# A change to a kernel

A Trainium2 kernel in Tile. Each change is traced through the code before it is run; then its result is given, and at the end why.

## The inputs

From the reference program:

~~~python
D_MODEL = 2048
BATCH = 1
SEQ = 512
DEPTH = 1
HEAD_DIM = 128
SB_HEADS = 8
DSA_HEADS = 8
IDX_HEADS = 16
IDX_DIM = 64
TOPK_MAX = 256
D_FF = 5632
CONV_WIDTH = 3
Q_BLOCK = 128
ROPE_THETA = 10000.0
NORM_EPS = 1e-6
N_MOD = 6
SB_WIDTH = SB_HEADS * HEAD_DIM
DSA_WIDTH = DSA_HEADS * HEAD_DIM
IDX_Q_WIDTH = IDX_HEADS * IDX_DIM
IN_SPLIT_SIZES = (SB_WIDTH, SB_WIDTH, SB_WIDTH, DSA_WIDTH, DSA_WIDTH, DSA_WIDTH,
                  IDX_Q_WIDTH, IDX_DIM, IDX_HEADS, D_MODEL, D_MODEL)
IN_WIDTH = 3 * SB_WIDTH + 3 * DSA_WIDTH + IDX_Q_WIDTH + IDX_DIM + IDX_HEADS + 2 * D_MODEL
kernel_name = "hybrid_stickbreak_dsa_convffn_adaln"
_drawn_inputs = setup_inputs
def setup_inputs(seed: int = 0) -> dict:
    key = jax.random.key(seed)
    ks = jax.random.split(key, 16)
    f32 = jnp.float32
    def nrm(k, shape, scale):
        return jax.random.normal(k, shape, f32) * scale
    x = nrm(ks[0], (BATCH, SEQ, D_MODEL), 1.0)
    c = nrm(ks[1], (BATCH, D_MODEL), 1.0)
    offset = jax.random.randint(ks[2], (BATCH, 1), 0, 4096, dtype=jnp.int32)
    positions = offset + jnp.arange(SEQ, dtype=jnp.int32)[None, :]
    w_in = nrm(ks[3], (DEPTH, D_MODEL, IN_WIDTH), D_MODEL ** -0.5)
    w_a = nrm(ks[4], (DEPTH, SB_WIDTH, D_MODEL), SB_WIDTH ** -0.5)
    w_b = nrm(ks[5], (DEPTH, DSA_WIDTH, D_MODEL), DSA_WIDTH ** -0.5)
    w_o = nrm(ks[6], (DEPTH, D_MODEL, D_MODEL), D_MODEL ** -0.5)
    w_ada = nrm(ks[7], (DEPTH, D_MODEL, N_MOD * D_MODEL), 0.1 * D_MODEL ** -0.5)
    b_ada = nrm(ks[8], (DEPTH, N_MOD * D_MODEL), 0.01)
    g_mix = 1.0 + nrm(ks[9], (DEPTH, D_MODEL), 0.02)
    g_ffn = 1.0 + nrm(ks[10], (DEPTH, D_MODEL), 0.02)
    w_up = nrm(ks[11], (DEPTH, D_MODEL, 2 * D_FF), D_MODEL ** -0.5)
    conv_w = nrm(ks[12], (DEPTH, CONV_WIDTH, 2 * D_FF), CONV_WIDTH ** -0.5)
    conv_b = nrm(ks[13], (DEPTH, 2 * D_FF), 0.01)
    w_down = nrm(ks[14], (DEPTH, D_FF, D_MODEL), D_FF ** -0.5)
    g_final = 1.0 + nrm(ks[15], (D_MODEL,), 0.02)
    return {"x": x, "c": c, "positions": positions, "w_in": w_in, "w_a": w_a, "w_b": w_b,
            "w_o": w_o, "w_ada": w_ada, "b_ada": b_ada, "g_mix": g_mix, "g_ffn": g_ffn,
            "w_up": w_up, "conv_w": conv_w, "conv_b": conv_b, "w_down": w_down,
            "g_final": g_final}
def setup_inputs(seed=0):
    import zlib
    import numpy as np
    out = dict(_drawn_inputs(seed))
    spreads = {}
    factors = {'b_ada': 3.272, 'g_mix': 3.894, 'g_ffn': 3.973, 'conv_b': 7.941, 'g_final': 2.749}
    for name, (base, spread) in spreads.items():
        noise = np.random.default_rng([zlib.crc32(name.encode()), seed]).standard_normal(out[name].shape)
        drawn = base * np.exp(spread * noise) if base else spread * noise
        out[name] = jnp.asarray(drawn.astype(out[name].dtype))
    for name, factor in factors.items():
        out[name] = (out[name] * factor).astype(out[name].dtype)
    return out
~~~

## The kernel

This version passes the check below. Parts that the changes do not touch are left out, as marked.

~~~python
from contextlib import ExitStack, contextmanager
from fractions import Fraction
import numpy as np
import concourse.bass as bass
import concourse.tile as tile
from concourse import mybir
from concourse._compat import with_exitstack
F32 = mybir.dt.float32
F32R = mybir.dt.float32r
BF16 = mybir.dt.bfloat16
I32 = mybir.dt.int32
AF = mybir.ActivationFunctionType
ALU = mybir.AluOpType
PSUM = bass.MemoryType.PSUM
P = 128
D = 2048
S = 512
KT = D // P
HD = 128
NH = 8
IDXH = 16
IDXD = 64
TOPK = 128
NQB = S // P
FF = 5632
NJ = FF // P
HALF = S // 2
MID = 16
D0, D1, D2 = 6, 2, 4
AT = [0, D0, D0 + MID, D0 + MID + D1, D0 + 2 * MID + D1]
NQ = 7
NU = 3
LAG = 1
K_ORDER = list(range(1, KT, 2)) + list(range(0, KT, 2))
SLOTS = 62
EPS = 1e-6
NEG = -1.0e30
UNSEEN = -3.0e38
TAKEN = -3.3e38
INV_FREQ = [
    1.0, 0.86596435, 0.7498942, 0.64938164, 0.56234133, 0.48696753, 0.4216965, 0.36517414,
    0.31622776, 0.27384198, 0.23713736, 0.2053525, 0.17782794, 0.15399265, 0.13335215, 0.1154782,
    0.1, 0.08659643, 0.074989416, 0.064938165, 0.05623413, 0.048696753, 0.04216965, 0.03651741,
    0.03162278, 0.027384195, 0.023713736, 0.020535251, 0.017782794, 0.015399265, 0.013335215,
    0.01154782, 0.01, 0.008659643, 0.0074989423, 0.0064938166, 0.0056234132, 0.0048696753,
    0.004216965, 0.0036517414, 0.0031622779, 0.0027384197, 0.0023713738, 0.002053525,
    0.0017782794, 0.0015399265, 0.0013335214, 0.001154782, 0.001, 0.00086596434, 0.0007498942,
    0.00064938166, 0.0005623413, 0.0004869675, 0.0004216965, 0.0003651741, 0.0003162278,
    0.00027384196, 0.00023713738, 0.0002053525, 0.00017782794, 0.00015399265, 0.00013335215,
    0.00011547819,
]
FREQ_ORDER = list(range(0, 64, 2)) + list(range(1, 64, 2))
def _turn_parts():
    pi = Fraction(314159265358979323846264338327950288419716939937510, 10**50)
    f = 1 / (2 * pi)
    parts, rest = [], f
    for bits in (14, 26, 38):
        q = Fraction(int(rest * 2**bits), 2**bits)
        parts.append(q)
        rest -= q
    f0, f1, f2 = parts
    return [float(v) for v in (f0, f1, f2, rest, f1 + f2 + rest, f2 + rest, f)]
@with_exitstack
def block_kernel(ctx: ExitStack, tc: tile.TileContext, A: dict, out: bass.AP):
    nc = tc.nc
    sb = ctx.enter_context(tc.tile_pool(name="sb", bufs=1))
    tiny = ctx.enter_context(tc.tile_pool(name="tiny", bufs=1))
    pp = ctx.enter_context(tc.tile_pool(name="pp", bufs=1, space=PSUM))
    dr = ctx.enter_context(tc.tile_pool(name="dr", bufs=1, space=bass.MemoryType.DRAM))
    counter = [0]
    def nm(s):
        counter[0] += 1
        return f"{s}_{counter[0]}"
    def t2k(tag, bufs, dt=F32, w=S):
        return sb.tile([P, w], dt, tag=tag, bufs=bufs, name=nm(tag))
    def slot(dt=F32):
        return t2k("F", SLOTS, dt)
    def acc():
        return pp.tile([P, S], F32, tag="acc", bufs=3, name=nm("acc"))
    def att():
        return pp.tile([P, S], F32, tag="att", bufs=4, name=nm("att"))
    def outs():
        return pp.tile([P, S], F32, tag="outs", bufs=1, name=nm("outs"))
    mm = nc.tensor.matmul
    act = nc.scalar.activation
    tt = nc.vector.tensor_tensor
    ts = nc.vector.tensor_scalar
    stt = nc.vector.scalar_tensor_tensor
    const = sb.tile([P, 5, P], F32, tag="const", name="const")
    ident, ones, negones, negtri, causal = (const[:, i, :] for i in range(5))
    vec = sb.tile([P, 96 + 2 * KT], F32, tag="vec", name="vec")
    nc.scalar.dma_start(vec, A["vecs"])
    b_ada = vec[:, :96]
    g_mix, g_ffn = (vec[:, 96 + i * KT : 96 + (i + 1) * KT] for i in range(2))
    mask = sb.tile([P, 2, P], BF16, tag="mask", name="mask")
    cw = sb.tile([P, 2 * NJ, 4], F32, tag="cw", name="cw")
    eps = tiny.tile([P, 1], F32, tag="eps", name="eps")
    nc.vector.memset(eps, EPS)
    def load(src, w=1024):
        raw = t2k("raw", 8, w=w)
        pins["load"] = nc.sync.dma_start(raw, src)
        return raw
    pins = {}
    def parts(raw, w=1024):
        wh = t2k("wh", 3, F32R, w)
        pins["wh"] = act(wh, raw, AF.Copy)
        wl = t2k("wl", 3, F32R, w)
        pins["wl"] = tt(wl, raw, wh.bitcast(F32), ALU.subtract)
        return wh, wl
    def prep(src, w=1024):
        return parts(load(src, w), w)
    def mm3(ps, lhs, rhs, first, last, check=True):
        (ah, al), (bh, bl) = lhs, rhs
        mm(ps, ah, bh, start=first, stop=False, skip_group_check=not check)
        mm(ps, ah, bl, start=False, stop=False, skip_group_check=not check)
        return mm(ps, al, bh, start=False, stop=last, skip_group_check=not check)
    def cols(w, k, n=P):
        return tuple(x[:, k * n : (k + 1) * n] for x in w)
    def proj(ps, chunks, rhs, per=8):
        if not isinstance(chunks, list):
            chunks = [chunks[c] for c in range(chunks.shape[0])]
        n = len(chunks) * per
        for c, src in enumerate(chunks):
            w = prep(src)
            for k in range(per):
                i = c * per + k
                mm3(ps, cols(w, k), rhs[i], i == 0, i == n - 1)
    def split(src, hi=None, lo=None):
        hi = slot(F32R) if hi is None else hi
        pins["hi"] = act(hi, src, AF.Copy)
        lo = slot(F32R) if lo is None else lo
        tt(lo, src, hi.bitcast(F32), ALU.subtract)
        return hi, lo
    def halves(t):
        return [tuple(x[:, i * HALF : (i + 1) * HALF] for x in t) for i in range(2)]
    def form_t(f, b1, b2):
        t = t2k("sp", 2)
        tt(t[:, :HALF], b1[:, HALF:], b1[:, :HALF], ALU.subtract)
        tt(t[:, HALF:], b2[:, HALF:], t[:, :HALF], ALU.subtract)
        f["T1"], f["T2"] = halves(split(t))
    def form_u(f, b1, b2):
        t = t2k("sp", 2)
        tt(t[:, :HALF], b2[:, HALF:], b1[:, HALF:], ALU.subtract)
        tt(t[:, HALF:], b2[:, :HALF], b1[:, :HALF], ALU.subtract)
        tt(t[:, HALF:], t[:, HALF:], t[:, :HALF], ALU.subtract)
        f["T3"], f["T4"] = halves(split(t))
    shared = {}
    def room(p):
        if p % 2 == 0:
            shared["B11"] = slot(F32R), slot(F32R)
        return tuple(x[:, p % 2 * HALF : (p % 2 + 1) * HALF] for x in shared["B11"])
    def forms(b, first, last):
        out = [{"B11": split(b(2 * p)[:, :HALF], *room(p))} for p in range(first, last)]
        for p in range(first, last):
            form_t(out[p - first], b(2 * p), b(2 * p + 1))
        for p in range(first, last):
            out[p - first]["B21"], out[p - first]["B22"] = halves(split(b(2 * p + 1)))
        for p in range(first, last):
            form_u(out[p - first], b(2 * p), b(2 * p + 1))
        return out
    units = [1]
    def unit(src, f, between=lambda *_: None, late=None):
        n = len(f)
        w = n * P
        bank = (acc, att)[units[0] % 2]
        units[0] += 1
        r1, r2, r3 = (bank()[:, :HALF] for _ in range(3))
        def product(ps, a, name, first, pairs=None):
            for p in pairs or range(n):
                last = mm3(ps, cols(a, p), f[p][name], first and p == 0, p == n - 1, check=False)
            return last
        a11 = load(src[0], w)
        a21 = load(src[2], w)
        a22 = load(src[3], w)
        a12 = load(src[1], w)
        product(r1, parts(a11, w), "B11", True)
        e = t2k("ta", 2)
        p1, p5 = e[:, :HALF], e[:, HALF:]
        act(p1, r1, AF.Copy)
        s = t2k("raw", 8, w=w)
        last_v = tt(s, a21, a22, ALU.add)
        product(r3, parts(s, w), "T1", True)
        last = act(p5, r3, AF.Copy)
        between(0, last, last_v)
        tt(s, s, a11, ALU.subtract)
        product(r2, parts(s, w), "T2", True)
        e = t2k("sp", 2)
        u2, u3 = e[:, :HALF], e[:, HALF:]
        last_v = tt(u2, r2, p1, ALU.add)
        if late:
            c1, c2 = slot(), slot()
            steps = late(c1, c2)
            tt(s, a12, s, ALU.subtract)
            tt(a11, a11, a21, ALU.subtract)
            tt(u3, p1, p5, ALU.add)
            product(r3, parts(s, w), "B22", False)
            b21 = parts(a11, w), parts(a12, w)
            tt(c1[:, HALF:], r3, u2, ALU.add)
            next(steps)
            product(r2, b21[0], "T3", False)
            t4 = parts(a22, w)
            next(steps)
            tt(c2[:, HALF:], r2, u3, ALU.add)
            next(steps)
            product(r1, b21[1], "B21", False)
            act(c1[:, :HALF], r1, AF.Copy)
            next(steps)
            at = n - n // 3 - 1
            with behind(product(r2, t4, "T4", False, range(at))):
                last = next(steps)
            with behind(last):
                product(r2, t4, "T4", False, range(at, n))
            tt(c2[:, :HALF], r2, p1, ALU.add)
            return c1, c2
        product(r1, parts(a12, w), "B21", False)
        c1, c2 = slot(), slot()
        last = act(c1[:, :HALF], r1, AF.Copy)
        between(1, last, last_v)
        tt(a11, a11, a21, ALU.subtract)
        product(r2, parts(a11, w), "T3", False)
        tt(u3, r2, p1, ALU.add)
        tt(c2[:, HALF:], u3, p5, ALU.add)
        tt(a12, a12, s, ALU.subtract)
        product(r3, parts(a12, w), "B22", False)
        tt(c1[:, HALF:], r3, u2, ALU.add)
        product(r2, parts(a22, w), "T4", False)
        tt(c2[:, :HALF], r2, p1, ALU.add)
        return c1, c2
    macc = sb.tile([P, 96, 2], F32, tag="macc", name="macc")
    mod = sb.tile([P, 96], F32, tag="mod", name="mod")
    amp = sb.tile([P, 2, KT], F32, tag="amp", name="amp")
    def ada_half(cb, t, half, tag=("raw", 8)):
        raw = t2k(*tag, w=1024)
        nc.sync.dma_start(raw, A["w_ada"][t * P : (t + 1) * P, half * 1024 : (half + 1) * 1024])
        return stt(raw, raw, 1.0, cb[half], ALU.mult, ALU.mult, accum_out=macc[:, t, half : half + 1])
    @contextmanager
    def behind(*pins):
        with ExitStack() as stack:
            for p in pins:
                stack.enter_context(tc.issue_after(p.ins))
            yield
    def ada_end(a, b):
        o = mod[:, a:b]
        if b - a == 1:
            stt(o, macc[:, a, 0:1], macc[:, a, 1:2], b_ada[:, a:b], ALU.add, ALU.add)
        else:
            tt(o, macc[:, a:b, 0], macc[:, a:b, 1], ALU.add)
            tt(o, o, b_ada[:, a:b], ALU.add)
    def c_spread():
        one = t2k("T", 2)[:1, :P]
        nc.vector.memset(one, 1.0)
        cb = []
        rows = [slot() for _ in range(2)]
        for i, row in enumerate(rows):
            nc.sync.dma_start(row[:1], A["c"][:, i * S : (i + 1) * S])
        cb.extend(t2k("raw", 8, w=1024) for _ in range(2))
        nc.sync.dma_start(cb[1], A["c"][:, 1024:].to_broadcast([P, 1024]))
        for i, row in enumerate(rows):
            ps = acc()
            mm(ps, one, row[:1], start=True, stop=True)
            act(cb[0][:, i * S : (i + 1) * S], ps, AF.Silu)
        act(cb[1], cb[1], AF.Silu)
        return cb
    cb = c_spread()
    c_col = tiny.tile([P, KT], F32, tag="c_col", name="c_col")
    nc.scalar.dma_start(c_col, A["c_col"])
    act(c_col, c_col, AF.Silu)
    def rms(squares, blocks=range(NQB), bank=outs):
        total = bank()
        at = slice(blocks[0] * P, (blocks[-1] + 1) * P)
        for b in blocks:
            for i, t in enumerate(squares):
                mm(total[:, b : b + 1], t[:, b * P : (b + 1) * P], ones[:, :1], start=b == blocks[0] and i == 0,
                   stop=i == len(squares) - 1, skip_group_check=True)
        r = tiny.tile([P, NQB], F32, tag="r", bufs=2, name=nm("r"))
        rb = r[:, blocks[0] : blocks[-1] + 1]
        act(rb, total[:, blocks[0] : blocks[-1] + 1], AF.Sqrt, scale=1.0 / D, bias=eps)
        nc.vector.reciprocal(rb, rb)
        wide = t2k("T", 2)
        for b in blocks:
            ts(wide[:, b * P : (b + 1) * P], ident, r[:, b : b + 1], None, ALU.mult)
        yield
        out = bank()
        mm(out[:, at], ones, wide[:, at], start=True, stop=True)
        yield out
    xt, total = [], None
    qi_ps = [acc() for _ in range(3)] + [att() for _ in range(4)]
    norm = None
    def next_x():
        x = slot()
        nc.sync.dma_start(x, A["x"][len(xt)])
        xt.append(x)
        sq = t2k("w", 2) if total else t2k("T", 2)
        act(sq, x, AF.Square)
        if total:
            tt(total, total, sq, ALU.add)
        return total or sq
    for k in range(KT):
        if k == 6:
            past = t2k("w", 2)[:, :P]
            with behind(pins["load"]):
                nc.sync.dma_start(const, A["consts"][:, :5])
                nc.sync.dma_start(past, A["consts"][:, 5])
            nc.gpsimd.tensor_copy(mask[:, 0, :], ident)
            nc.gpsimd.tensor_copy(mask[:, 1, :], past)
        t = KT + k
        for half in range(2):
            ada_half(cb, t, half, {0: ("wl", 3), 1: ("wh", 3)}.get(k, ("raw", 8)))
        if not k:
            total = next_x()
        x = xt[k]
        if k == KT - 1:
            norm = rms([total])
            next(norm)
        ada_end(t, t + 1)
        stt(amp[:, 0, k : k + 1], mod[:, t : t + 1], 1.0, g_mix[:, k : k + 1], ALU.add, ALU.mult)
        h0 = slot(F32R), slot(F32R)
        act(h0[0], x, AF.Copy, scale=amp[:, 0, k : k + 1])
        stt(h0[1], x, amp[:, 0, k : k + 1], h0[0].bitcast(F32), ALU.mult, ALU.subtract)
        w = prep(A["w_qi"][k], NQ * P)
        for j in range(NQ):
            mm3(qi_ps[j], cols(w, j), h0, k == 0, k == KT - 1)
            if k == KT - 1 and j == 0:
                rstd = t2k("T", 2)
                act(rstd, next(norm), AF.Copy)
        for _ in range(2 if k == 8 else 1):
            if len(xt) < KT:
                total = next_x()
    dram = lambda name, n, w=S: [dr.tile([P, w], F32, tag=f"{name}{i}", name=f"{name}{i}") for i in range(n)]
    save = nc.gpsimd.dma_start
    qid, hd_, vd, rd = dram("qid", 8), dram("hd", KT // 2), dram("vd", 8), dram("rd", 1)[0]
    save(rd, rstd)
    def modulate(x, k, which, h, at=slice(0, S)):
        xn = t2k("w", 2)
        tt(xn[:, at], x[:, at], rstd[:, at], ALU.mult)
        act(h[:, at], xn[:, at], AF.Identity, scale=amp[:, which, k : k + 1],
            bias=mod[:, 48 * which + k : 48 * which + k + 1])
        return h
    def evac(ps, rows=slice(0, P)):
        o = slot()
        act(o[rows], ps[rows], AF.Copy)
        return o
    EARLY = (9,)
    h = []
    f = [{} for _ in range(KT // 2)]
    def forms_late(p):
        form_t(f[p], xt[2 * p], xt[2 * p + 1])
        form_u(f[p], xt[2 * p], xt[2 * p + 1])
    pv = None
    def ada_tile(k):
        last = [ada_half(cb, k, half) for half in range(2)][1]
        ada_end(k, k + 1)
        return last
    ada_tile(0)
    for k in range(KT):
        modulate(xt[k], k, 0, xt[k])
        hi, lo = slot(F32R), slot(F32R)
        act(hi, xt[k], AF.Copy)
        with behind(*([ada_tile(k + 1)] if k + 1 < KT else [])):
            tt(lo, xt[k], hi.bitcast(F32), ALU.subtract)
        h.append((hi, lo))
        w = prep(A["w_va"][k])
        if k == 0:
            for j in range(NQ):
                save(qid[j], evac(qi_ps[j]))
            pv = [outs()] + [acc() for _ in range(3)] + [att() for _ in range(4)]
        if k % 2 == 0:
            save(hd_[k // 2], xt[k])
        for i in range(8):
            mm3(pv[i], cols(h[k], i % 4), cols(w, i // 4, S), k == 0, k == KT - 1)
        if k in EARLY:
            forms_late(EARLY.index(k))
    for i in range(8):
        save(vd[i], evac(pv[i]))
    TN = IDXD + IDXH
    made = list(range(len(EARLY)))
    td_tail = dram("tail", 1)[0]
    ps = acc()
    for c in range(2):
        w = prep(A["w_tail"][c], 8 * TN)
        for k in range(8):
            mm3(ps[:TN], cols(w, k, TN), h[8 * c + k], c + k == 0, c + k == 8)
        forms_late(made[-1] + 1)
        made.append(made[-1] + 1)
    save(td_tail[:TN], evac(ps, slice(0, TN))[:TN])
    xd = dram("xd", 64)
    for j, (src, dst) in enumerate(((A["w_qi7"], qid[7]), (A["w_x0"][0], xd[0]), (A["w_x0"][1], xd[1]))):
        ps = (acc, att)[j % 2]()
        for c in range(2):
            w = prep(src[c])
            for k in range(8):
                i = 8 * c + k
                last = mm3(ps, cols(w, k), h[i], i == 0, i == KT - 1)
                if j == 2 and k % 2:
                    p = i // 2
                    f[p]["B21"], f[p]["B22"] = halves(h[i])
                    f[p]["B11"] = room(p)
                    for o, t in zip(f[p]["B11"], h[i - 1]):
                        act(o, t[:, :HALF], AF.Copy)
            p = len(made)
            if p < KT // 2:
                forms_late(p)
                made.append(p)
        save(dst, evac(ps))
    assert len(made) == KT // 2
    odd = {2 * p + 1: h[2 * p + 1] for p in range(KT // 2)}
    def rope_tables():
        f0, f1, f2, f3, f123, f23, fr = _turn_parts()
        inv = tiny.tile([64, 1], F32, tag="inv", name="inv")
        nc.scalar.dma_start(inv, A["inv_freq"])
        pos = t2k("T", 2, I32)[:64]
        nc.scalar.dma_start(pos, A["positions"].to_broadcast([64, S]))
        turn = [t2k("w", 2)[:64] for _ in range(2)]
        def nearest(o, i, step):
            m = 1.5 * 2.0**23 * step
            ts(o, i, m, m, ALU.add, ALU.subtract)
        for half in range(2):
            at = slice(half * HALF, (half + 1) * HALF)
            q1, q2 = (t[:, at] for t in turn)
            tmp = sb.tile([P, 5 * HALF], F32, tag="soft", name=nm("soft"))[:64]
# ... lines 421 to 458 left out
        TWO_PI = float(np.nextafter(np.float32(2 * np.pi), np.float32(0)))
        q1, q2 = turn
        for n, step in enumerate((64, 32)):
            o = t2k("raw", 8, w=1024)
            for i in range(P // step):
                at = slice(step * i, step * i + step)
                act(o[at, :S], q1[:step], AF.Sin, scale=TWO_PI)
                act(o[at, S:], q2[:step], AF.Sin, scale=TWO_PI if i % 2 else -TWO_PI)
                if i % 2:
                    yield
            save(rope_d[n], o)
    rope_d = dram("rope", 2, 2 * S)
    corr = macc[:, : 2 * NQ, :].rearrange("p (j a) b -> p j (a b)", a=2)
    def shift_queries():
        rows = [t2k(tag, 2) for tag in ("w", "T") for _ in range(2)]
# ... lines 474 to 484 left out
        for j in range(NQ):
            for half in range(2):
                w = sb.tile([P, 1024], F32, tag="soft", name=nm("soft"))
                nc.sync.dma_start(w, A["w_qiT"][j, :, half * 1024 : (half + 1) * 1024])
                for i in range(2):
                    at = w[:, i * S : (i + 1) * S]
                    n = 2 * half + i
                    stt(at, at, 1.0, rows[n], ALU.mult, ALU.mult, accum_out=corr[:, j, n : n + 1])
                yield
        tt(corr[:, :, :2], corr[:, :, :2], corr[:, :, 2:], ALU.add)
        tt(corr[:, :, 0], corr[:, :, 0], corr[:, :, 1], ALU.add)
    def rope_steps(src, dst, cosv, sinv, half, n, a, b):
        tt(a[:n], src[:n], cosv[:n], ALU.mult)
        for i in range(0, n, 2 * half):
            lo, hi = slice(i, i + half), slice(i + half, i + 2 * half)
            act(b[lo], src[hi], AF.Copy)
            act(b[hi], src[lo], AF.Copy)
        yield
        tt(b[:n], b[:n], sinv[:n], ALU.mult)
        for o in dst:
            tt(o, a[:n], b[:n], ALU.add)
    def rope(src, dst, cosv, sinv, half, n=P):
        for _ in rope_steps(src, dst, cosv, sinv, half, n, t2k("ta", 2), t2k("sp", 2)):
            pass
    td_index = dram("index", 9)
    def index_ropes():
# ... lines 511 to 515 left out
        for j in range(9):
            r = t2k("w", 2)
            soft = sb.tile([P, 10 * P], F32, tag="soft", name=nm("soft"))
            tmp = soft[:, :S], soft[:, S : 2 * S]
            if j < 8:
# ... lines 521 to 526 left out
                yield from rope_steps(r, [r], *tabs, 32, P, *tmp)
            else:
                save(r[:TN], td_tail[:TN])
                yield
                yield from rope_steps(r, [r[:64], r[64:]], *tabs, 32, 64, *tmp)
            save(td_index[j], r)
    ada_left = [(t, half) for t in range(32, 80) for half in range(2)]
    def some_ada(n=1, tag=("raw", 8)):
        for _ in range(n):
            if ada_left:
                ada_half(cb, *ada_left.pop(0), tag)
    def beside():
        for task in (rope_tables(), shift_queries(), index_ropes()):
            yield from task
        while True:
            some_ada(1, ("soft", 1))
            yield
    work = beside()
    for u in range(1, 32):
        def between(i, *pins):
            with behind(*pins):
                next(work)
                if i:
                    some_ada()
# ... lines 551 to 555 left out
    def fetch(src, rows=slice(0, P)):
        t = slot()
        save(t[rows], src[rows])
        return t
# ... lines 560 to 564 left out
    def values(g, vs):
        pv = [att() for _ in range(NQB)]
        w = prep(A["w_vb"][g, 0])
        for c in range(8):
            ahead = prep(A["w_vb"][g, c + 1]) if c < 7 else None
            for k in range(2):
                i = 2 * c + k
# ... lines 572 to 578 left out
    def strips(a, b, c):
        return [b[:, 3 * P : 4 * P], c[:, : 2 * P], b[:, : 3 * P], a[:, : 4 * P]]
    def of_soft(soft):
        return soft[:, 6 * P :], soft[:, : 4 * P], soft[:, 4 * P : 6 * P]
    bias = [causal]
    def indexer():
        kiR = split(fetch(td_index[8]))
        tail = fetch(td_tail, slice(0, TN))
        raw = [fetch(td_index[j]) for j in range(2)]
        yield
        wps = outs()
# ... lines 590 to 592 left out
        wi = tiny.tile([P, NQB, IDXH], F32, tag="wi", name="wi")
# ... lines 594 to 596 left out
        def stacked(j, a):
            hi, lo = slice(a * IDXD, (a + 1) * IDXD), slice((1 - a) * IDXD, (2 - a) * IDXD)
            both = slot(F32R)
            act(both[hi], raw[j][hi], AF.Copy)
            tt(both[lo], raw[j][hi], both[hi].bitcast(F32), ALU.subtract)
            return both
        def score(j, a, both):
            for b in range(1, NQB):
# ... lines 605 to 611 left out
                if j + a == 0:
                    last = ts(sc, r[:, :W], weight, None, ALU.mult)
                else:
                    last = stt(sc, r[:, :W], weight, sc, ALU.mult, ALU.add)
            return last
        pair = [stacked(0, a) for a in range(2)]
        yield
        for j in range(8):
            if j + 2 < 8:
                raw.append(fetch(td_index[j + 2]))
            yield score(j, 0, pair[0])
            later = [stacked(j + 1, a) for a in range(2)] if j + 1 < 8 else None
            yield score(j, 1, pair[1])
            pair = later
# ... lines 626 to 629 left out
        for b in range(1, NQB):
            sc = bias[b]
            for i in range(TOPK // 8):
                m8 = tiny.tile([P, 8], F32, tag="m8", bufs=2, name=nm("m8"))
# ... lines 634 to 638 left out
    def run(work, n=1):
        for _ in range(n):
            last = next(work, None)
        return last
# ... lines 643 to 654 left out
    def stick_1(hd):
# ... lines 656 to 659 left out
        soft = sb.tile([P, 10 * P], F32, tag="soft", name=nm("soft"))
# ... lines 661 to 672 left out
    def stick_2(zs, soft):
        for n in (1, 2, 0):
            sp = of_soft(soft)[n]
            last = stt(sp, zs[n][:, : sp.shape[1]], 0.0, sp, ALU.max, ALU.add)
        one, two, three, _ = strips(*of_soft(soft))
        later = t2k("T", 2)
        a, b = later[:, 2 * P : 3 * P], later[:, : 2 * P]
        tt(a, two[:, P:], one, ALU.add)
        tt(b[:, :P], three[:, P : 2 * P], two[:, :P], ALU.add)
        tt(b[:, P:], three[:, 2 * P :], a, ALU.add)
        return (a, b), last
    def stick_3(zs, soft, later):
# ... lines 685 to 691 left out
        ):
            mm(o, negtri if tri else negones, i, start=False, stop=True, skip_group_check=True)
        w = t2k("w", 2), t2k("w", 2), t2k("sp", 2)
        for n in (1, 2, 0):
            W = (S, S, 2 * P)[n]
            act(w[n][:, :W], zs[n][:, :W], AF.Exp)
        return strips(*w)
    def stick_4(hd, w, vs):
        o = outs()
        for i, kb in enumerate((3, 1, 2, 0)):
            mm(o[:, kb * P :], vs[kb][:, hd % 4 * HD : (hd % 4 + 1) * HD], w[NQB - 1 - kb], start=i == 0, stop=i == 3,
               skip_group_check=True)
        ya[hd] = evac(o)
        if hd < 4:
            save(yad[hd], ya[hd])
            ya[hd] = None
# ... lines 708 to 711 left out
    before = None
    fetched = {}
    def fetch_pair(hd):
        if hd < NH:
            fetched[hd] = [fetch(xd[16 + 2 * hd + i]) for i in range(2)]
    def turned(hd):
        pair = fetched.pop(hd)
        fetch_pair(hd + 1)
        for t in pair:
            rope(t, [t], cosT, sinT, 64)
        return pair
    td = dram("td", KT)
    for hd in range(NH):
# ... lines 725 to 727 left out
        if before:
            stick_4(*before, va)
            if hd % 4 == 0:
                va = [fetch(vd[hd + b]) for b in range(NQB)]
        run(fill, 1 if hd < 4 else 2)
        if hd == NH - 1:
            cosT, sinT = (fetch(rope_d[0][:, i * S : (i + 1) * S]) for i in range(2))
# ... lines 735 to 742 left out
        before = hd, stick_3(*state, later)
# ... lines 744 to 750 left out
    def sparse_1(q, k):
        m = tiny.tile([P, NQB], F32, tag="m", bufs=2, name=nm("m"))
        s = tiny.tile([P, NQB], F32, tag="s", bufs=2, name=nm("s"))
        soft = sb.tile([P, 10 * P], F32, tag="soft", name=nm("soft"))
        lg = strips(*(acc() for _ in range(3)))
        p = strips(*of_soft(soft))
        for b in (2, 0, 1, 3):
            W = (b + 1) * P
# ... lines 759 to 766 left out
    def sparse_2(p, s):
        nc.vector.reciprocal(s, s)
        for b in (2, 0, 1, 3):
            last = ts(p[b], p[b], s[:, b : b + 1], None, ALU.mult)
        return last
    def sparse_3(p):
        tps = [acc() for _ in range(3)]
        tp = strips(*tps)
        pT = t2k("w", 2), t2k("T", 2), t2k("T", 2)
        for b in (2, 0, 1, 3):
            for kb in range(b + 1):
                nc.tensor.transpose(tp[b][:, kb * P : (kb + 1) * P], p[b][:, kb * P : (kb + 1) * P], ident)
        for n in (1, 2, 0):
            W = (S, S, 2 * P)[n]
            act(pT[n][:, :W], tps[n][:, :W], AF.Copy)
        return strips(*pT)
    def sparse_4(hd, pT, vs, y):
        o = outs()
        for b in range(NQB):
            for kb in range(b + 1):
                mm(o[:, b * P : (b + 1) * P], vs[kb][:, hd % 4 * HD : (hd % 4 + 1) * HD],
                   pT[b][:, kb * P : (kb + 1) * P], start=kb == 0, stop=kb == b)
        y.append(evac(o))
    def branch_a():
        w = prep(A["w_a"][0])
        g = fetch(xd[32])
        for j in range(KT):
            ahead = (prep(A["w_a"][j + 1]), fetch(xd[34 + 2 * j])) if j + 1 < KT else (None, None)
            ps = att()
            for k in range(NH):
# ... lines 797 to 805 left out
    before = None
# ... lines 807 to 817 left out
        before = hd, sparse_3(p), vb[hd // 4]
# ... lines 819 to 823 left out
    ada_end(32, 48)
    ts(mod[:, 32:48], mod[:, 32:48], 1.0, None, ALU.add)
    y = [split(o) for o in y]
    f = []
    merged = []
    for j in range(KT):
        t = t2k("w", 2)
        save(t, td[j])
        g = fetch(xd[33 + 2 * j])
        merged.append(g)
        ps = acc()
        w = prep(A["w_b"][j])
        for k in range(NH):
            mm3(ps, cols(w, k), y[k], k == 0, k == NH - 1)
        tt(g, ps, g, ALU.mult)
        last = tt(g, g, t, ALU.add)
        if j % 2:
            if j < 12:
                with behind(last):
                    some_ada()
            f += forms(merged.__getitem__, j // 2, j // 2 + 1)
    x1d = [dr.tile([P, S], F32, tag=f"x1d{j}", name=f"x1d{j}") for j in range(KT)]
    x1t = dr.tile([P, NQB, D], F32, tag="x1t", name="x1t")
    x1 = []
    to_turn = []
    def turn():
        if to_turn:
            j, x = to_turn.pop(0)
            ps = outs()
            for b in range(NQB):
                nc.tensor.transpose(ps[:, b * P : (b + 1) * P], x[:, b * P : (b + 1) * P], ident)
            o = slot()
            act(o, ps, AF.Copy)
            save(x1t[:, :, j * P : (j + 1) * P], o.rearrange("p (b f) -> p b f", b=NQB))
    def between(i, *pins):
        turn()
        with behind(*pins):
            if i:
                some_ada()
    def residual(c, j, x, at=slice(0, S)):
        stt(c[:, at], c[:, at], mod[:, 32 + j : 33 + j], x[:, at], ALU.mult, ALU.add)
    sums = []
    L, R = slice(0, HALF), slice(HALF, S)
    def norm_late(c1, c2):
        c, sq = (c1, c2), (t2k("ta", 2), t2k("sp", 2))
        total, rstd = att(), outs()
        wide = t2k("T", 2)
        r = tiny.tile([P, NQB], F32, tag="r", bufs=2, name=nm("r"))
        def add_up(t, blocks, first=False):
            for b in blocks:
                mm(total[:, b : b + 1], t[:, b * P : (b + 1) * P], ones[:, :1], start=first and b == blocks[0],
                   stop=True, skip_group_check=True)
        def tile_of(i, at):
            residual(c[i], KT - 2 + i, xr[i], at)
            act(sq[i][:, at], c[i][:, at], AF.Square)
        def invert(a):
            act(r[:, a : a + 2], total[:, a : a + 2], AF.Sqrt, scale=1.0 / D, bias=eps)
            nc.vector.reciprocal(r[:, a : a + 2], r[:, a : a + 2])
            for b in range(a, a + 2):
                ts(wide[:, b * P : (b + 1) * P], ident, r[:, b : b + 1], None, ALU.mult)
        def spread(at):
            return mm(rstd[:, at], ones, wide[:, at], start=True, stop=True, skip_group_check=True)
        tile_of(0, R)
        yield
        add_up(sums[0], range(NQB), True)
        add_up(sq[0], range(2, 4))
        yield
        tile_of(1, R)
        yield
        add_up(sq[1], range(2, 4))
        invert(2)
        tile_of(0, L)
        yield
        def finish_left():
            tile_of(1, L)
            for i in range(2):
                nc.gpsimd.dma_start(x1d[KT - 2 + i], c[i])
        norm2.extend([rstd, finish_left, lambda: [add_up(t, range(2)) for t in sq] + [invert(0)], lambda: spread(L)])
        yield spread(R)
    norm2 = []
    for u in range(KT // 2):
        xr = []
        for j in (2 * u, 2 * u + 1):
            xr.append(t2k("w", 2))
            nc.gpsimd.dma_start(xr[-1], A["x"][j])
        late = norm_late if u == KT // 2 - 1 else None
        both = sb.tile([P, 10 * P], F32, tag="soft", name=nm("soft"))
        for i, c in enumerate(unit(A["w_o"][u], f, between, late)):
            j = 2 * u + i
            if not late:
                residual(c, j, xr[i])
                nc.gpsimd.dma_start(x1d[j], c)
                to_turn.append((j, c))
                sq = t2k("T", 2) if j == 0 else both[:, i * S : (i + 1) * S]
                act(sq, c, AF.Square)
                if j:
                    nc.gpsimd.dma_start(sums[0], sq, accum_op=ALU.add)
                else:
                    sums.append(sq)
        if u == KT // 2 - 2:
            some_ada(len(ada_left))
            ada_end(48, 80)
            stt(amp[:, 1, :], mod[:, 64:80], 1.0, g_ffn, ALU.add, ALU.mult)
    rstd, finish_left, *left_norm = norm2
    with behind(sig):
        nc.scalar.dma_start(cw, A["conv"])
    yd = [dr.tile([P, 2 * S], F32, tag=f"yd{j}", name=f"yd{j}") for j in range(NJ // 2)]
    def conv(u, j):
        t = t2k("w", 2)
        act(t, u, AF.Identity, scale=cw[:, j, 2:3], bias=cw[:, j, 3:4])
        stt(t[:, 1:], u[:, : S - 1], cw[:, j, 1:2], t[:, 1:], ALU.mult, ALU.add)
        stt(t[:, 2:], u[:, : S - 2], cw[:, j, 0:1], t[:, 2:], ALU.mult, ALU.add)
        return t
    def finish(j, ua, ub):
        a = conv(ua, 2 * j)
        act(a, a, AF.Silu)
        b = conv(ub, 2 * j + 1)
        tt(a, a, b, ALU.mult)
        nc.gpsimd.dma_start(yd[j // 2][:, j % 2 * S : (j % 2 + 1) * S], a)
    ups = [bank() for bank in (acc, att) for _ in range(NU)]
    f = [{} for _ in range(KT // 2)]
    def plain(k, operands, w=None):
        w = w or prep(A["w_up0"][k], 2 * NU * P)
        for i, ps in enumerate(ups):
            for at, b in operands:
                (wh, wl), (bh, bl) = cols(w, i), b
                o = ps[:, at]
                mm(o, wh, bh, start=k == 0 and at == R, stop=False, skip_group_check=True)
                mm(o, wh, bl, start=False, stop=False, skip_group_check=True)
                last = mm(o, wl, bh, start=False, stop=k == KT - 1, skip_group_check=True)
        return last
    def modulated(k, at):
        x = modulate(x1[k], k, 1, x1[k], at)[:, at]
        q = f[k // 2]
        if k % 2:
            if at == R:
                t = split_room[k // 2] = slot(F32R), slot(F32R)
                q["B21"], q["B22"] = halves(t)
            return split(x, *q["B22" if at == R else "B21"])
        if at == R:
            right = halves((slot(F32R),))
            return split(x, right[0][0], right[1][0])
        q["B11"] = split(x, *room(k // 2))
        return q["B11"]
    split_room = {}
    AHEAD = 3
    first_w = []
    for j in range(KT):
        if j == KT - 2:
            first = modulated(0, R)
            hi = pins["hi"]
            with behind(hi):
                finish_left()
        x = slot()
        nc.gpsimd.dma_start(x, x1d[j])
        x1.append(x)
    right = [first]
    for k in range(1, AHEAD):
        with behind(hi):
            right.append(modulated(k, R))
        if k == 1:
            second = pins["hi"]
    for k in range(AHEAD):
        with behind(*([second] if k == 2 else [])):
            first_w.append(prep(A["w_up0"][k], 2 * NU * P))
        last = plain(k, [(R, right[k])], first_w[k])
        if k < len(left_norm):
            with behind(last, second):
                left_norm[k]()
    for p in range(KT // 2):
        for k in (2 * p, 2 * p + 1):
            if k < AHEAD:
                plain(k, [(L, modulated(k, L))], first_w[k])
            elif k % 2:
                x = split(modulate(x1[k], k, 1, x1[k]))
                f[p]["B21"], f[p]["B22"] = halves(x)
                plain(k, [(slice(0, S), x)])
            else:
                plain(k, [(L, modulated(k, L)), (R, modulated(k, R))])
        if p >= LAG:
            form_t(f[p - LAG], x1[2 * (p - LAG)], x1[2 * (p - LAG) + 1])
            form_u(f[p - LAG], x1[2 * (p - LAG)], x1[2 * (p - LAG) + 1])
    for form in (form_t, form_u):
        for p in range(KT // 2 - LAG, KT // 2):
            form(f[p], x1[2 * p], x1[2 * p + 1])
    ups = [evac(ps) for ps in ups]
    gate_row = dr.tile([1, D], F32, tag="gate", name="gate")
    gate_sum = [dr.tile([P, 1024], F32, tag=f"gates{half}", name=f"gates{half}") for half in range(2)]
    def last_gate():
        for k in range(KT):
            for half in range(2):
                w = sb.tile([P, 1024], F32, tag="soft", name=nm("soft"))
                nc.sync.dma_start(w, A["w_gate"][k, :, half * 1024 : (half + 1) * 1024])
                yield
                act(w, w, AF.Copy, scale=c_col[:, k : k + 1])
                save(gate_sum[half], w, **({"accum_op": ALU.add} if k else {}))
                yield
        for b in range(4):
            w = sb.tile([P, 1024], F32, tag="soft", name=nm("soft"))
            nc.sync.dma_start(w[:, :S], gate_sum[b // 2][:, b % 2 * S : (b % 2 + 1) * S])
            nc.sync.dma_start(w[:1, S:], A["b_gate"][:, b * S : (b + 1) * S])
            yield
            ps = outs()
            mm(ps[:1], ones[:, :1], w[:, :S], start=True, stop=True)
            stt(w[:1, S:], ps[:1], 1.0, w[:1, S:], ALU.add, ALU.add)
            save(gate_row[:, b * S : (b + 1) * S], w[:1, S:])
            yield
    def beside_up(i, *pins):
        turn()
        with behind(*pins):
            run(gate)
    gate = last_gate()
    for j in range(NU, NJ):
        if j < 2 * NU:
            finish(j - NU, *ups[2 * (j - NU) : 2 * (j - NU) + 2])
# ... lines 1039 to 1043 left out
    TB = [(t, b) for b in range(4) for t in range(NQB)]
    sumd = {tb: dr.tile([P, S], F32, tag=f"sumd{tb}", name="sumd{}{}".format(*tb)) for tb in TB}
    add_to = lambda o, i: nc.gpsimd.dma_start(o, i, accum_op=ALU.add)
    def bank(b):
        return [att() for _ in range(4)] if b % 2 == 0 else [acc() for _ in range(3)] + [outs()]
    def two_tiles(p):
        r = load(yd[p])
        return [split(r[:, i * S : (i + 1) * S]) for i in range(2)]
# ... lines 1052 to 1065 left out
    def pair_forms(f, first):
        for p in range(MID // 2):
            r = load(yd[first // 2 + p])
            make_forms(f[p], p, r[:, :S], r[:, S:])
            yield
    def make_forms(q, p, b1, b2):
        q["B11"] = split(b1[:, :HALF], *room(p))
        form_t(q, b1, b2)
        form_u(q, b1, b2)
        q["B21"], q["B22"] = halves(split(b2))
    def pair_ahead(first, p):
        src = yd[first // 2 + p]
        if p % 2:
            r = t2k("ta", 2), t2k("ta", 2)
        else:
            both = sb.tile([P, 1024], F32, tag="soft", name=nm("soft"))
            r = both[:, :S], both[:, S:]
        for i in range(2):
            nc.sync.dma_start(r[i], src[:, i * S : (i + 1) * S])
        return r
    def forms_ahead(f, first):
        n = MID // 2
        r = [pair_ahead(first, p) for p in range(2)]
        yield
        for p in range(n):
            if 1 <= p < n - 1:
                r.append(pair_ahead(first, p + 1))
            with behind(pins["wh"], pins["wl"]):
                make_forms(f[p], p, *r[p])
            yield
    def strassen_down(v, src, f, done, step=lambda i: None):
        r1, rb = [att() for _ in range(2)], [att() for _ in range(2)]
        ra, rc = [acc() for _ in range(2)], [acc(), outs()]
        groups = range(len(f) // 2)
        def product(ps, raw, name, g, first):
            w = parts(raw)
            for k in range(2):
                for i in range(2):
                    mm3(ps[i], cols(f[2 * g + k][name], i), cols(w, k, S), first and g + k == 0,
                        g == groups[-1] and k == 1, check=False)
# ... lines 1106 to 1150 left out
    def keep(tb, c):
        add_to(sumd[tb], c)
# ... lines 1153 to 1155 left out
    def first_sum(tb, c):
        save(sumd[tb], c)
        made[0] += 1
        if made[0] % 2 == 0:
            run(forms1)
# ... lines 1161 to 1164 left out
    def second_forms(i):
        if i in (0, 1, 3, 5, 7):
            run(forms2)
        if i == 6:
            y.extend(two_tiles(AT[2] // 2))
    strassen_down(1, A["w_down1"][1], f1, keep, second_forms)
    def second_sum(tb, c):
        keep(tb, c)
        if tb in ((NQB - 1, 1), (NQB - 1, 3)):
            run(forms2)
    plain_down(A["w_down2"], y, range(AT[2] // 2, AT[3] // 2), second_sum)
    base = {}
    strassen_down(0, A["w_down3"][0], f2, keep, lambda i: run(forms2) if i < 2 else None)
    y, last_w = [], {}
    row0 = []
# ... lines 1180 to 1183 left out
    def base_steps():
        for n in range(10):
# ... lines 1186 to 1188 left out
            if 1 <= n < 9:
                (t, b), x = at_work[n - 1]
                with behind(pins["wl"]):
                    tt(x, x, row0[b], ALU.mult)
                add_to(x, x1t[:, t, b * S : (b + 1) * S])
# ... lines 1194 to 1197 left out
    def sum_here(tb, c):
        add_to(c, sumd[tb])
        base[tb] = c
    bases = base_steps()
    def last_operands(i):
        run(bases)
        if i == 3:
            for p in range(AT[4] // 2, NJ // 2):
                y.extend(two_tiles(p))
        elif i > 3:
            last_weights(i - 4)
    def last_weights(b):
        for c in range(D2 // 2):
            raw = load(A["w_down4"][b, c])
            for i in range(2):
                last_w[b, 2 * c + i] = split(raw[:, i * S : (i + 1) * S])
    strassen_down(1, A["w_down3"][1], f2, sum_here, last_operands)
    run(bases, 10)
    def rows_of(src):
        both = [t2k("raw", 8, w=1024) for _ in range(2)]
        for v, r in enumerate(both):
            nc.sync.dma_start(r, src[:, v * 1024 : (v + 1) * 1024].to_broadcast([P, 1024]))
        return [both[b // 2][:, b % 2 * S : (b % 2 + 1) * S] for b in range(4)]
    row, g_row = rows_of(gate_row), rows_of(A["g_row"])
    def operands(t):
        for b in range(2):
            base[t, b] = fetch(sumd[t, b])
        return [fetch(x1t[:, t, b * S : (b + 1) * S]) for b in range(2, 4)]
    def finish_tokens(t, xs, s):
        r = tiny.tile([P, NQB], F32, tag="r", bufs=2, name=nm("r"))
        tt(r[:, :2], s[:, :2], s[:, 2:], ALU.add)
        tt(r[:, 2:3], r[:, :1], r[:, 1:2], ALU.add)
        act(r[:, 3:], r[:, 2:3], AF.Sqrt, scale=1.0 / D, bias=eps)
        nc.vector.reciprocal(r[:, 3:], r[:, 3:])
        for b, x in enumerate(xs):
            if t == NQB - 1 and b < 2:
                act(x, x, AF.Copy, scale=r[:, 3:])
            else:
                stt(x, x, r[:, 3:], g_row[b], ALU.mult, ALU.mult)
            nc.sync.dma_start(out[t][:, b * S : (b + 1) * S], x)
    ps, before = [], None
    x1_part = operands(0)
    for t in range(NQB):
        ahead = operands(t + 1) if t + 1 < NQB else None
        xs = []
        s = tiny.tile([P, NQB], F32, tag="s", bufs=2, name=nm("s"))
        for b in range(4):
# ... lines 1245 to 1250 left out
            if b < 2:
                part = t2k("w", 2)
                tt(part, o, row[b], ALU.mult)
                tt(x, x, part, ALU.add)
            else:
                tt(x, o, x, ALU.add)
                tt(x, x, row[b], ALU.mult)
# ... lines 1258 to 1264 left out
        before = t, xs, s
        x1_part = ahead
    finish_tokens(*before)
def _layout(i):
# ... lines 1269 to 1295 left out
    def tiles(m):
        k, n = m.shape
        return asc(m.reshape(k // 1024, 8, P, n // P, P).transpose(3, 0, 2, 1, 4)).reshape(n // P, k // 1024, P, 1024)
# ... lines 1299 to 1310 left out
    def quarters(m1, m2):
        k, n = m1.shape
        m = np.stack([m1, m2]).reshape(2, k // 256, 2, P, n // P, P)
        return asc(m.transpose(4, 0, 2, 3, 1, 5)).reshape(n // P, 4, P, k // 2)
# ... lines 1315 to 1321 left out
    up = i["w_up"][0]
    first = up.reshape(D, 2, NJ, P)[:, :, :NU].transpose(0, 2, 1, 3)
    a["w_up0"] = asc(first).reshape(KT, P, 2 * NU * P)
    a["w_up"] = quarters(up[:, NU * P : FF], up[:, FF + NU * P :])
    cv = np.concatenate([i["conv_w"][0], i["conv_b"]], axis=0)
    a["conv"] = asc(cv.reshape(4, 2, NJ, P).transpose(3, 2, 1, 0)).reshape(P, 2 * NJ, 4)
    wd = i["w_down"][0]
    def plain(first, n):
        m = wd[first * P : (first + n) * P].reshape(n // 2, 2, P, 4, S)
        return asc(m.transpose(3, 0, 2, 1, 4)).reshape(4, n // 2, P, 2 * S)
    def strassen(first):
        m = wd[first * P : (first + MID) * P].reshape(MID // 4, 2, 2, P, 2, 2, S)
        return asc(m.transpose(4, 0, 5, 2, 3, 1, 6)).reshape(2, MID // 4, 4, P, 2 * S)
# ... lines 1335 to 1340 left out
def kernel(**inputs):
# ... lines 1342 to 1346 left out
    for name, a in arrays.items():
        maps[f"in_{name}"] = a
        aps[name] = nc.dram_tensor(f"in_{name}", a.shape, mybir.dt.from_np(a.dtype), kind="ExternalInput").ap()
    out = nc.dram_tensor("out_x", (NQB, P, D), F32, kind="ExternalOutput").ap()
# ... lines 1351 to 1355 left out
~~~

## The check

Each version is built for the chip and then run in the instruction-level simulator with its race detector on. The run must end, and the outputs must be finite and agree with the reference within bounds. A version can fail by a data race, a semaphore race, a deadlock, NaN or inf, wrong values, a read of memory that it has not written, or a refusal by the build. The simulator fills memory that was never written with NaN and refuses most reads of bytes that still belong to an earlier tile. Tile gives a tile its slot at its first write; tiles of one tag take their slots in the order in which the code first writes them, while other ready work may be reordered; a deadlock over slots is found when the kernel is built.

## Change 1, to the kernel above

~~~diff
--- before.py
+++ after.py
@@ -32,7 +32,7 @@
 NU = 3
 LAG = 1
 K_ORDER = list(range(1, KT, 2)) + list(range(0, KT, 2))
-SLOTS = 62
+SLOTS = 60
 EPS = 1e-6
 NEG = -1.0e30
 UNSEEN = -3.0e38
~~~

### Trace

1. The diff has one hunk. `SLOTS = 62` becomes `SLOTS = 60`. The only printed user is `t2k("F", SLOTS, dt)` inside `slot()`: tag `F` in SBUF, tiles [128, 512] of 4 bytes, 2 KiB per partition each. No shape, index, bank or instruction changes.

2. Space: the tag shrinks by 4 KiB per partition, so a refusal for lack of space cannot come from this hunk. What remains is whether 60 slots are enough at the point of greatest demand.

3. Demand in the first part. `c_spread` takes 2 rows, `next_x` fills `xt` up to 16, and `h0` takes 2 per trip of k. With 16 + 2 plus a few `h0` pairs, the count stays far below 60.

4. The modulate loop. Every k writes `hi, lo = slot(F32R), slot(F32R)`, so `h` reaches 32 tiles, and `xt` keeps 16 for the later forms: 48. At k = 9, `forms_late(0)` adds 2 in `form_t` and 2 in `form_u` (each `halves(split(t))` is two tiles cut in halves), and `xt[0]`, `xt[1]` end. The count is 50. The eight `evac(pv)` tiles are transient: each goes out by `save` and frees its slot. This closes even with fewer than eight at once.

5. General count. With p forms made, the live tiles are `xt` 16 - 2p, `h` 32, forms 4p, or 48 + 2p. `made` starts as [0]. The two `w_tail` trips make p = 1 and 2. In the j loop, j = 0 makes 3 and 4, j = 1 makes 5 and 6, j = 2 makes 7 at c = 0. After p = 6 the steady count is 48 + 14 = 62, exactly the old constant.

6. Can any `h` tile end before that? The products of j = 1 and j = 2 both read all `h[i]`. Even tiles also feed `act(o, t[:, :HALF], AF.Copy)` into `room(p)` at j = 2, and odd tiles become `B21`/`B22`. The copies write new `F` tiles, which come in code order after the forms of p = 6. No `h` tile can therefore free a slot first.

7. Does the old value itself survive? At 62, the `evac(ps)` at the end of j = 1 would be tile 63. The `tt` lines of `form_t(7)` and `form_u(7)` write only `sp` tiles (2 buffers) and may run ahead. Once the splits of p = 6 are done, both `sp` buffers are free, the two forms of p = 7 read `xt[14]` and `xt[15]`, and those end. The count falls to 60, and the evacuation fits. The number 62 is thus accounted for.

8. Now the same place at 60. Before p = 6: `xt[12..15]` 4, `h` 32, forms 0 to 5 24, total 60, all full. `form_t(6)` and `form_u(6)` can write both `sp` tiles without an `F` slot, after which `xt[12]` and `xt[13]` end: 58. The split of `form_t(6)` takes 2: 60. Its `sp` buffer is released, and `form_t(7)` may write there.

9. Next is `form_u(6)`: `hi = slot(F32R)` and `act(hi, src, AF.Copy)` need a slot. Live: `xt[14..15]` 2, `h` 32, forms 24, `T1/T2` of p = 6 2, total 60. Could `xt[14]` and `xt[15]` end? They need the `tt` lines of `form_u(7)`, whose `sp` tile needs a buffer. One holds `form_t(7)`, whose split comes after that of `form_u(6)` in `F` order. The other holds `form_u(6)` itself until `hi` and `lo` are written. The cycle is closed.

10. Could other work break it? The evacuation of j = 0 was before p = 5 and its `save` releases it. Matmuls of j = 1 and j = 2 may proceed but release no `F` tile, by step 6. The saves of `hd_` read `xt` only and wait for nothing here. No release is left.

11. Later phases (`stick_1`, `indexer`, `strassen_down` and others) are partly left out. They are not needed, since the stall comes earlier.

12. Forecast: a slot deadlock on tag `F`, at the split of `form_u` for p = 6 during the j = 1 product, found when the kernel is built. It rests on counts from printed lines and holds on every order that keeps one tag's first writes in code order. No race or wrong value comes before it, since the build does not finish.

Verdict before the run: it deadlocks (chance of passing: 4 in 100).

### Result

The version deadlocked.

~~~text
DeadlockException: Deadlock detected!
Tile F_379_1973 (needed by I-1974, InstActivation from kernel.py::130) is waiting for a slot of tag 'F' of pool 'sb' (bufs=60); all of that tag's slots are held by F_135_683, F_144_727, F_168_863, F_169_864, F_191_937, F_192_938, F_199_981, F_200_982, F_207_1026, F_208_1027, F_215_1070, F_216_1071, F_223_1115, F_224_1116, F_231_1159, F_232_1160, F_239_1204, F_240_1205, F_247_1248, F_248_1249, F_255_1293, F_256_1294, F_263_1337, F_264_1339, F_266_1345, F_267_1347, F_269_1352, F_270_1353, F_277_1397, F_278_1398, F_285_1441, F_286_1442, F_293_1486, F_294_1487, F_301_1530, F_302_1531, F_309_1575,  [cut]
Tile sp_393_2030 (needed by I-2031, InstTensorTensor from kernel.py::143) is waiting for a slot of tag 'sp' of pool 'sb' (bufs=2); all of that tag's slots are held by sp_378_1969, sp_390_2023.
Tile raw_439_2344 (needed by I-2345, InstDMACopy from kernel.py::101) is waiting for a slot of tag 'raw' of pool 'sb' (bufs=8); all of that tag's slots are held by raw_407_2097, raw_409_2101, raw_410_2103, raw_414_2135, raw_428_2244, raw_438_2342, raw_4_82, raw_5_83.
Tile wh_424_2208 (needed by I-2209, InstActivation from kernel.py::106) is waiting for a slot of tag 'wh' of pool 'sb' (bufs=3); all of that tag's slots are held by wh_411_2105, wh_415_2137, wh_421_2178.
If the tiles on a line above must be live at the same time, raise bufs= for their tag or give some of them another tag.
  line 1351, in kernel: with tile.TileContext(nc) as tc:
~~~

## Trying a fix

Step 9 found it: `F_379_1973`, the `hi` of `form_u` for p = 6, lacks one of 60 slots; `sp_378_1969` is its source, `sp_390_2023` and waiting `sp_393_2030` belong to p = 7. Forms 6 and 7 must follow the `room` copies of j = 2, which release even `h` tiles.

~~~diff
--- before.py
+++ after.py
@@ -399,5 +399,5 @@
                         act(o, t[:, :HALF], AF.Copy)
             p = len(made)
-            if p < KT // 2:
+            if p < KT // 2 and (j, c) != (1, 1):
                 forms_late(p)
                 made.append(p)
~~~

Forms 0 to 5 fill 60 slots. The subtractions of p = 6 run ahead into both `sp` buffers and end two `xt` tiles, so the evacuation of j = 1 fits. Rooms 0 and 2 peak at 60, then fall to 54; forms 6 reach 58, rooms 4 and 6 peak at 60, and forms 7 leave 56. Values stay alike. The main risk is a later demand above 60 in left-out lines, chiefly the down projections. Chance of passing: 62 in 100.

The patched version deadlocked.

~~~text
DeadlockException: Deadlock detected!
Tile soft_2668_16532 (needed by I-16533, InstDMACopy from kernel.py::1016) is waiting for a slot of tag 'soft' of pool 'sb' (bufs=1); all of that tag's slots are held by soft_2637_16282.
Tile F_2636_16279 (needed by I-16280, InstActivation from kernel.py::856) is waiting for a slot of tag 'F' of pool 'sb' (bufs=60); all of that tag's slots are held by F_2464_15353, F_2465_15354, F_2478_15447, F_2479_15448, F_2483_15518, F_2484_15520, F_2489_15549, F_2490_15551, F_2492_15557, F_2493_15559, F_2495_15564, F_2496_15565, F_2503_15619, F_2504_15621, F_2509_15650, F_2510_15652, F_2512_15658, F_2513_15660, F_2521_15718, F_2522_15720, F_2527_15749, F_2528_15751, F_2530_15757, F_2531_15759, F_2533_15764, F_2534_15765, F_2541_15819, F_2542_15821, F_2547_15850, F_2548_15852, F_2550_15858, [cut]
[cut]
~~~

### A second try, on top of the first

The first fault is gone; another that it hid now shows. `F_2636_16279`, needed at line 856, is `o` in `turn()`, called by `beside_up` in the first up unit. The holder list is cut, but the code recounts to 60: `f` holds 56, and four of the six evacuated `ups` remain after `finish(0)`. `finish` for the other pairs stands behind the first unit, likely also behind its own `w` tiles. So `o` would be tile 61, and `c1`, `c2` with the four reach 62. `soft_2637_16282`, the first gate tile, likely waits behind that unit, which blocks `soft_2668_16532`. The shrink to 60 set it off. A repair must end all `ups` before the first unit writes `o`: all three `finish` calls move into its first trip. Shedding forms would not do, since the units read them all.

~~~diff
--- before.py
+++ after.py
@@ -1036,5 +1036,6 @@
     for j in range(NU, NJ):
         if j < 2 * NU:
-            finish(j - NU, *ups[2 * (j - NU) : 2 * (j - NU) + 2])
+            for i in range(NU) if j == NU else ():
+                finish(i, *ups[2 * i : 2 * i + 2])
         elif j < 2 * NU + 2:
             x = t2k("T", 2)
~~~

Each `ups` pair ends with its two `conv` calls, and `finish` writes only `w` tiles, so the six evacuations can pass two at a time. The first unit then starts at 56 forms plus a tile or two to turn, and `o`, `c1` and `c2` fit in 60. The values and the halves of `yd` stay the same. The remaining risk is a third place above 60 in the partly hidden down projections, which hold 56 forms plus base tiles. Chance of passing: 60 in 100.

The patched version passed the check.

The run confirms the cure of both slot cycles for the check, with `SLOTS = 60` kept; it was not run on a chip. The first hunk alone cleared only the first fault; the second was not tested alone. Forms 6 follow just half the copies of j = 2. That the patch "must end all `ups`" before the first unit's `o` is stricter than the count asks: ending four of the six would leave 58 tiles and the same two free slots as before the change, though that was not run. One tile, that of j = 13, is left to turn when the first unit starts, since `between(0, ...)` of the last `w_o` unit turns that of j = 12. The waits inside that unit were guessed. Given up: form 6 beside j = 1, and the `finish` calls spread over three trips.

## Why change 1 failed

Tiles of one tag are first written in code order, so a full tag moves on only if a live tile ends without needing a later tile of that tag. At form 6 that release also needed a buffer of `sp`, which has two. Before the change the two further `F` slots let form 6 split and so gave both buffers back.

The run of the first patch showed a second place under the same rule. In the up phase the 56 tiles of forms are read by every unit, and the four evacuated `ups` tiles left after `finish(0)` were ended only by `finish` calls placed in later trips. With 62 slots, two were free for `o`, `c1` and `c2`, since `o` ends at its save. With 60 none was. Calling `finish` for all three pairs in the first trip needs no further `F` tile and brings the count back to the forms and the one tile still to be turned.

On a chip. The build stops while the instructions are being ordered, so no program exists and nothing reaches a chip.

The trace in hindsight. Steps 8 and 9 decided it, and they hold. Step 4 has a false count: "The count is 50" at k = 9. There `h` holds 20 tiles, so the count is 16 + 20 + 4 - 2 = 38; 50 is reached once `h` has all 32. The later counts start from 48 + 2p and are unaffected.

The result settles step 10's question whether other work could break the cycle. Step 11 set the later phases aside, which is enough for a forecast of the first stall but not for a repair: the up phase also needed more than 60 slots until the second patch moved the `finish` calls.

To carry over. When a slot count is lowered, count the live tiles in code order at every tight place, not only the first, and follow whether the release that would free a slot itself needs another full tag, here `sp` with two buffers, or stands behind work that needs the slot.
